# A change to a kernel

A Trainium2 kernel in raw Bass. Each change is traced through the code before it is run; then its result is given, and at the end why.

## The inputs

From the reference program:

~~~python
D_MODEL = 2048
BATCH = 1
SEQ = 256
DEPTH = 1
CHUNK = 64
HEAD_DIM = 64
N_HEADS_SWA = 16
N_KV_SWA = 4
N_HEADS_FOX = 16
WINDOW = 128
WINDOW_CHUNKS = WINDOW // CHUNK
Q_BLOCK = 128
ROPE_THETA = 10000.0
D_FF = 5632
CONV_W = 3
EPS = 1e-5
NEG_INF = -1e30
MIX_WIDTH = (N_HEADS_SWA + N_HEADS_FOX) * HEAD_DIM
SWA_Q = N_HEADS_SWA * HEAD_DIM
SWA_KV = N_KV_SWA * HEAD_DIM
FOX_W = N_HEADS_FOX * HEAD_DIM
IN_SPLITS = (SWA_Q, SWA_KV, SWA_KV, FOX_W, FOX_W, FOX_W, N_HEADS_FOX)
IN_WIDTH = SWA_Q + 2 * SWA_KV + 3 * FOX_W + N_HEADS_FOX
kernel_name = "hymba_swa_sink_fox_convffn"
_drawn_inputs = setup_inputs
def setup_inputs(seed: int = 0) -> dict:
    key = jax.random.key(seed)
    ks = jax.random.split(key, 14)
    f32 = jnp.float32
    x = jax.random.normal(ks[0], (BATCH, SEQ, D_MODEL), f32)
    norm_mix = 1.0 + 0.02 * jax.random.normal(ks[1], (DEPTH, D_MODEL), f32)
    w_in = jax.random.normal(ks[2], (DEPTH, D_MODEL, IN_WIDTH), f32) * D_MODEL ** -0.5
    sinks = 0.5 * jax.random.normal(ks[3], (DEPTH, N_HEADS_SWA), f32)
    b_f = jax.random.uniform(ks[4], (DEPTH, N_HEADS_FOX), f32, 1.0, 5.0)
    w_o = jax.random.normal(ks[5], (DEPTH, MIX_WIDTH, D_MODEL), f32) * MIX_WIDTH ** -0.5
    norm_ffn = 1.0 + 0.02 * jax.random.normal(ks[6], (DEPTH, D_MODEL), f32)
    w_up = jax.random.normal(ks[7], (DEPTH, D_MODEL, 2 * D_FF), f32) * D_MODEL ** -0.5
    conv_w = jax.random.normal(ks[8], (DEPTH, CONV_W, 2 * D_FF), f32) * CONV_W ** -0.5
    conv_b = 0.01 * jax.random.normal(ks[9], (DEPTH, 2 * D_FF), f32)
    w_down = jax.random.normal(ks[10], (DEPTH, D_FF, D_MODEL), f32) * D_FF ** -0.5
    norm_final = 1.0 + 0.02 * jax.random.normal(ks[11], (D_MODEL,), f32)
    return {"x": x, "norm_mix": norm_mix, "w_in": w_in, "sinks": sinks, "b_f": b_f,
            "w_o": w_o, "norm_ffn": norm_ffn, "w_up": w_up, "conv_w": conv_w,
            "conv_b": conv_b, "w_down": w_down, "norm_final": norm_final}
def setup_inputs(seed=0):
    import zlib
    import numpy as np
    out = dict(_drawn_inputs(seed))
    spreads = {}
    factors = {'norm_mix': 5.78, 'sinks': 8.0, 'norm_ffn': 3.85, 'conv_b': 8.0, 'norm_final': 2.909}
    for name, (base, spread) in spreads.items():
        noise = np.random.default_rng([zlib.crc32(name.encode()), seed]).standard_normal(out[name].shape)
        drawn = base * np.exp(spread * noise) if base else spread * noise
        out[name] = __import__('jax').numpy.asarray(drawn.astype(out[name].dtype))
    for name, factor in factors.items():
        out[name] = (out[name] * factor).astype(out[name].dtype)
    return out
~~~

## The kernel

This version passes the check below. Parts that the changes do not touch are left out, as marked.

~~~python
import numpy as np
import concourse.bass as bass
from concourse import mybir
from contextlib import ExitStack
F32 = mybir.dt.float32
R32 = mybir.dt.float32r
ALU = mybir.AluOpType
ACT = mybir.ActivationFunctionType
AX = mybir.AxisListType
P = 128
D = 2048
S = 256
KB = D // P
MT = S // P
HD = 64
NKV = 4
NH = 16
F = 5632
FB = F // P
EPS = 1e-5
QSCALE = HD ** -0.5
COL_QA, COL_KA, COL_VA = 0, 1024, 1280
COL_QF, COL_KF, COL_VF, COL_F = 1536, 2560, 3584, 4608
RING = 4
WARM = 9
LEAD = 3
TILE = 1024
VA_COLS = 256 + NH
SLOT = 4 * VA_COLS
QUADS = 4
UP_STEPS = FB // 2
QUAD_STEPS = 13
UP_DVE_STEPS = 4
GROUPS = D // 512
DOWN_TILES = FB // 2
T_KA = 4
T_QUAD = 8
QUAD_TILES = 16
T_WOA = T_QUAD + QUADS * QUAD_TILES
WOA_UNITS = 3
T_WOB = T_WOA + 4 * WOA_UNITS
WO_UNITS = 8
T_UP = T_WOB + 4 * (WO_UNITS - WOA_UNITS)
UP_TILES = 8
T_DOWN = T_UP + UP_STEPS * UP_TILES
HALF = 768
T_END = T_DOWN + GROUPS * DOWN_TILES
WOA_ORDER = [(u, kt) for kt in (0, 2, 1, 3) for u in range(WOA_UNITS)]
SLOTS_LOOP = {0: ["S0"], 2: ["S1"], 3: ["T0"], 4: ["V0", "S2"], 5: ["T1"], 6: ["V1", "S3"], 7: ["T2"],
              8: ["V2"], 9: ["T3"], 10: ["V3"]}
SLOTS_TAIL = {0: ["S0"], 1: ["S1"], 2: ["S2"], 3: ["T0", "S3"], 4: ["V0", "T1"], 5: ["V1", "T2"],
              6: ["V2", "T3"], 7: ["V3"]}
BIAS_SLOTS = [4, 5, 6, 8, 9, 10, 12, 13]
def at_slot(slots, s, kind):
    return [int(e[1]) for e in slots.get(s, []) if e[0] == kind]
class Steps:
    def __init__(self, eng, sem):
        self.eng, self.sem, self.base, self.k, self.i, self.per = eng, sem, 0, 0, 0, 0
    def loop(self, i, first, per):
        self.base, self.k = self.base + self.k - first * per, 0
        self.i, self.per = i, per
    def end(self, passes_end):
        assert self.k == self.per, f"steps per pass: {self.k}"
        self.base, self.k, self.i, self.per = self.base + passes_end * self.per, 0, 0, 0
    def done(self, ins):
        ins.then_inc(self.sem, 1)
        self.k += 1
    def wait(self):
        self.eng.wait_ge(self.sem, self.i * self.per + (self.base + self.k))
class Sbuf:
    def __init__(self, nc):
        self.nc, self.cursor = nc, (nc.sbuf_base + 63) // 64 * 64
# ... lines 73 to 76 left out
def program(nc, x, norm_mix, w_in, sinks, b_f, w_o, norm_ffn, w_up, conv_w, conv_b, w_down, norm_final,
            ident_c, tri_c, mask_a_c, mask_b_c, cos_c, sin_c, out):
    ctx = ExitStack()
    with ctx:
        sbuf = Sbuf(nc)
        sb = sbuf.place
        def ps(name, shape):
            return ctx.enter_context(nc.psum_tensor(name, shape, F32))
        def sem(name):
            return ctx.enter_context(nc.semaphore(name))
# ... lines 87 to 93 left out
        ident = sb("ident", [P, P])
        ones = sb("ones", [P, P])
        cst = sb("cst", [P, 384])
# ... lines 97 to 115 left out
        cos_r = sb("cos_r", [P, S])
        sin_r = sb("sin_r", [P, S])
        swap = sb("swap", [P, 2, S])
        rope_a = sb("rope_a", [P, 2, S])
        r1b = sb("r1b", [P, S])
        mask_a = sb("mask_a", [P, 384])
        mask_b = sb("mask_b", [P, 384])
        fg = sb("fg", [P, 8, MT, NH])
        nlf_hi = sb("nlf_hi", [P, MT, NH], R32)
        nlf_lo = sb("nlf_lo", [P, MT, NH], R32)
        ident_r = sb("ident_r", [NH, NH], R32)
        nft_hi = sb("nft_hi", [NH, S], R32)
        nft_lo = sb("nft_lo", [NH, S], R32)
        fcum = sb("fcum", [P, MT, NH])
        fq = sb("fq", [P, MT, 4])
        nsink = sb("nsink", [P, MT, NH])
        nsq = sb("nsq", [P, MT, 4])
        stat = sb("stat", [P, 4, 5, 4])
        bf_b = sb("bf_b", [P, NH])
# ... lines 135 to 142 left out
        key_bias = sb("key_bias", [P, NH, 384])
# ... lines 144 to 160 left out
        sc_ps = ps("sc_ps", [P, 2, 512])
        tr_ps = ps("tr_ps", [P, 2, 512])
        pv_ps = ps("pv_ps", [P, 512])
        x_banks = [acc[0][:], acc[2][:], acc[1][:], sc_ps[:, 0], sc_ps[:, 1], tr_ps[:, 0], tr_ps[:, 1], pv_ps[:]]
        d_w = [sem(f"d_w{i}") for i in range(RING)]
        d_x = [sem(f"d_x{i}") for i in range(4)]
        d_id, d_nrm, d_cnv, d_cst, d_gf, d_out = (sem(n) for n in (
            "d_id", "d_nrm", "d_cnv", "d_cst", "d_gf", "d_out"))
        hi_done, lo_done, mm_done = sem("hi_done"), sem("lo_done"), sem("mm_done")
        act_step, dve_step, pool_step = sem("act_step"), sem("dve_step"), sem("pool_step")
        cst_t, cst_c = sem("cst_t"), sem("cst_c")
        x_t, xhi, xlo = sem("x_t"), sem("xhi"), sem("xlo")
        evac_d, evac_a = sem("evac_d"), sem("evac_a")
        ones_s = sem("ones_s")
        rms1_root, rms1_done, diag_done, rms1_ps, r1b_done = (sem(n) for n in (
            "rms1_root", "rms1_done", "diag_done", "rms1_ps", "r1b_done"))
        f_abs, f_ln, nlf_s, fcum_ps, fcum_s, nft_ps, nft_hi_s, nft_lo_s, bias_ps, bias_s = (sem(n) for n in (
            "f_abs", "f_ln", "nlf_s", "fcum_ps", "fcum_s", "nft_ps", "nft_hi_s", "nft_lo_s",
            "bias_ps", "bias_s"))
        tri_s, kta_s, swap_s, krope_s, nsink_s, quad_s = (sem(n) for n in (
            "tri_s", "kta_s", "swap_s", "krope_s", "nsink_s", "quad_s"))
        scores_s, read_s, negmax_s, exp_s, prob_s, pt_ps, pt_s, pv_s, mixhi_s, mixlo_s = (sem(n) for n in (
            "scores_s", "read_s", "negmax_s", "exp_s", "prob_s", "pt_ps", "pt_s", "pv_s", "mixhi_s", "mixlo_s"))
        xcols_s, xt_ps, xts_s, yt_s, ysq_s, yhi_s, ylo_s, yt_ps, ynat_s, ysum_s, y2_ps, y2_root, r2_s = (sem(n) for n in (
            "xcols_s", "xt_ps", "xts_s", "yt_s", "ysq_s", "yhi_s", "ylo_s", "yt_ps", "ynat_s", "ysum_s", "y2_ps",
            "y2_root", "r2_s"))
        pad_s, u_s, c0_s, conv_s, silu_s, gated_s, ghi_s, glo_s = (sem(n) for n in (
            "pad_s", "u_s", "c0_s", "conv_s", "silu_s", "gated_s", "ghi_s", "glo_s"))
        z_s, zsq_s, z_tot, z_root, z_rms, fin_a, fin_d = (sem(n) for n in (
            "z_s", "zsq_s", "z_tot", "z_root", "z_rms", "fin_a", "fin_d"))
        win = w_in[0].rearrange("(t c p) n -> t p c n", p=P, c=4)
        wo = w_o[0].rearrange("(t c p) n -> t p c n", p=P, c=4)
        wup = w_up[0].rearrange("(t c p) n -> t p c n", p=P, c=4)
        wdn = w_down[0].rearrange("(t c p) n -> t p c n", p=P, c=2)
        def narrow(t, slot):
            return t[:, slot, 0:TILE].rearrange("p (c n) -> p c n", c=4)
        def wide(t, slot):
            return t[:, slot, 0:TILE].rearrange("p (c n) -> p c n", c=2)
        def with_gates(t, slot):
            return t[:, slot].rearrange("p (c n) -> p c n", c=4)
        flat = prob[:].rearrange("p a b n -> p (a b n)")
        rows = flat[:, D:D + 5 * P].rearrange("p (j n) -> p j n", j=5)
# ... lines 203 to 212 left out
        def tap(j, b, n=1):
            return cst[:, bass.ds(32 + 88 * j + b, n)]
        block = ctx.enter_context(nc.Block())
        @block.sync
        def _(sp):
            sp.dma_start(rows[0:KB, 0], norm_mix.rearrange("a (b p) -> (a b) p", p=P)).then_inc(d_nrm, 16)
            for c in range(4):
                for m in range(MT):
                    sp.dma_start(nat[:, m, c * 512:(c + 1) * 512],
                                 x[0, m * P:(m + 1) * P, c * 512:(c + 1) * 512]).then_inc(d_x[c], 16)
                sp.dma_start(with_gates(raw, c)[:, :, 0:256], win[c][:, :, COL_VA:COL_VA + 256]).then_inc(d_w[c], 16)
                sp.dma_start(with_gates(raw, c)[:, :, 256:VA_COLS], win[c][:, :, COL_F:COL_F + NH]).then_inc(d_w[c], 16)
            def load(t, slot, dst, src):
                sp.wait_ge(lo_done, t - (RING - 1))
                sp.dma_start(dst, src).then_inc(d_w[slot], 16)
            def load_unit(t, w, col, kts=range(4)):
                for k, kt in enumerate(kts):
# ... lines 230 to 253 left out
        def _(pool):
            pool.memset(ones[:], 1.0).then_inc(ones_s, 1)
            for j in range(3):
                pool.dma_start(rows[0:2 * FB, 1 + j], conv_w[0, j].rearrange("(b p) -> b p", p=P)).then_inc(d_cnv, 16)
            pool.dma_start(rows[0:2 * FB, 4], conv_b.rearrange("a (b p) -> (a b) p", p=P)).then_inc(d_cnv, 16)
            for dst, src in ((cos_t[:], cos_c), (sin_t[:], sin_c), (tri_f[:], tri_c), (mask_a[:], mask_a_c),
                             (mask_b[:], mask_b_c), (nsink[:, 0], sinks[0].partition_broadcast(P)),
                             (nsink[:, 1], sinks[0].partition_broadcast(P)), (bf_b[:], b_f[0].partition_broadcast(P))):
                pool.dma_start(dst, src).then_inc(d_cst, 16)
            for c in range(4):
                pool.wait_ge(d_x[c], 32)
            pool.wait_ge(kta_s, 4)
            pool.wait_ge(evac_a, 1)
            pool.wait_ge(nlf_s, 2)
            pool.wait_ge(fcum_s, 1)
            pool.wait_ge(nsink_s, 1)
            with pool.Fori(0, QUADS) as j:
                pool.wait_ge(mixlo_s, j * 4 + 1)
                pool.tensor_copy(kq[:], kta[:, bass.ds(j, 1), :].rearrange("p a n -> p (a n)"))
                pool.tensor_copy(vq[:], va[:, :, bass.ds(j * HD, HD)])
                pool.tensor_copy(fq[:], fcum[:, :, bass.ds(j * 4, 4)])
                pool.tensor_copy(nsq[:], nsink[:, :, bass.ds(j * 4, 4)]).then_inc(quad_s, 1)
            pool.wait_ge(read_s, 4 * QUADS + 1)
            pool.tensor_copy(xcols[:], nat[:, :, 0:2 * P]).then_inc(xcols_s, 1)
            with pool.Fori(1, WO_UNITS) as u:
                pool.wait_ge(xt_ps, u)
                pool.tensor_copy(xcols[:], nat[:, :, bass.ds(u * 2 * P, 2 * P)]).then_inc(xcols_s, 1)
            pool.wait_ge(mm_done, T_DOWN)
            pool.dma_start(gfin[:], norm_final.partition_broadcast(P)).then_inc(d_gf, 16)
        @block.scalar
        def _(act):
            act.dma_start(ident[:], ident_c).then_inc(d_id, 16)
            act.dma_start(rows[KB:2 * KB, 0], norm_ffn.rearrange("a (b p) -> (a b) p", p=P)).then_inc(d_nrm, 16)
            st = Steps(act, act_step)
            def split_hi(t, slot):
                act.wait_ge(d_w[slot], (t - slot) * (16 // RING) + 32)
                if not (isinstance(t, int) and t < RING):
                    act.wait_ge(mm_done, t - (RING - 1))
                n = SLOT if isinstance(t, int) and t < T_KA else TILE
                act.activation(hi[:, slot, 0:n], raw[:, slot, 0:n], ACT.Copy).then_inc(hi_done, 1)
            act.wait_ge(cst_t, 1)
            act.activation(cst[:, 0:2 * KB], pv_ps[:, 0:2 * KB], ACT.Copy).then_inc(cst_c, 1)
            act.wait_ge(cst_c, 1)
            split_hi(0, 0)
            for c in range(KB):
                act.wait_ge(x_t, c // 2 + 1)
                act.activation(act_hi[:, c], x_banks[c // 2][:, (c % 2) * S:(c % 2 + 1) * S], ACT.Copy,
                               scale=g1[:, c:c + 1]).then_inc(xhi, 1)
                if c in (7, 11):
                    split_hi(c // 4, c // 4)
            def rope_swap(bank, scale):
                for o in range(0, P, 32):
                    i = o ^ 32
                    ins = act.activation(swap[o:o + 32].rearrange("p a n -> p (a n)"), bank[i:i + 32, :], ACT.Copy, scale=scale)
                ins.then_inc(swap_s, 1)
            def values(bank, dst):
                act.activation(dst[:, 0], bank[:, 0:S], ACT.Copy, scale=r1c[:, 0:1])
                act.activation(dst[:, 1], bank[:, S:2 * S], ACT.Copy, scale=r1c[:, 1:2]).then_inc(evac_a, 1)
            split_hi(3, 3)
            act.wait_ge(d_x[3], 32)
# ... lines 314 to 322 left out
            for s in range(4):
# ... lines 324 to 330 left out
                if s == 1:
                    act.wait_ge(f_abs, 1)
                    st.done(act.activation(fg[:, 2], fg[:, 1], ACT.Exp, scale=-1.0))
                    st.wait()
                    act.activation(fg[:, 3], fg[:, 2], ACT.Ln, bias=1.0).then_inc(f_ln, 1)
                if s == 2:
                    act.wait_ge(rms1_ps, 1)
                    act.activation(r1b[:], sc_ps[:, 0, 0:S], ACT.Copy).then_inc(r1b_done, 1)
                if s == 3:
                    act.wait_ge(mm_done, T_KA + 4)
                    rope_swap(acc[1], 1.0)
                    act.wait_ge(fcum_ps, 1)
                    act.activation(fcum[:].rearrange("p a n -> p (a n)"), pv_ps[:, 0:MT * NH], ACT.Copy,
                                   scale=-1.0).then_inc(fcum_s, 1)
                    act.wait_ge(cst_t, 2)
                    act.activation(cst[:, 2 * KB:384], pv_ps[:, 128:480], ACT.Copy).then_inc(cst_c, 1)
                    act.wait_ge(krope_s, 1)
                    for h in range(2):
                        for e in range(2):
                            act.activation(kta[h * 64:h * 64 + 64, e::2, :], rope_b[e * 64:e * 64 + 64],
                                           ACT.Copy).then_inc(kta_s, 1)
            def attention(s, slots, q):
                for p in at_slot(slots, s - 1, "S"):
                    act.wait_ge(negmax_s, q * 4 + (p + 1))
                    for t in range(2):
                        for h in range(2):
                            pr = prob[:, p, h, 0:128] if t == 0 else prob[:, p, h, 128:384]
                            ins = act.activation(pr, pr, ACT.Exp, bias=stat[:, p, 0, 2 * t + h:2 * t + h + 1],
                                                 accum_out=stat[:, p, 1, 2 * t + h:2 * t + h + 1])
                    if p < 2:
                        ins = act.activation(stat[:, p, 3], stat[:, p, 2], ACT.Exp)
                    ins.then_inc(exp_s, 1)
                for e in slots.get(s, []):
                    p = int(e[1])
                    if e[0] == "T":
                        act.wait_ge(pt_ps, q * 4 + (p + 1))
                        act.activation(prob_t[:, p % 2], tr_ps[:, :, 0:384], ACT.Copy).then_inc(pt_s, 1)
                    if e[0] == "V":
                        act.wait_ge(pv_s, q * 4 + (p + 1))
                        chunk = q * 2 + (p if p < 2 else 8 + p - 2)
                        act.activation(mix_hi[:, bass.ds(chunk, 1), :].rearrange("p a n -> p (a n)"), pv_ps[:, 0:S],
                                       ACT.Copy).then_inc(mixhi_s, 1)
            def quad(j, attend):
                for s in range(QUAD_TILES):
                    split_hi(j * QUAD_TILES + (T_QUAD + s + LEAD), (s + LEAD) % RING)
                    if s == 4:
                        act.wait_ge(mm_done, j * QUAD_TILES + (T_QUAD + 4))
                        act.wait_ge(krope_s, j + 1)
                        rope_swap(acc[0], QSCALE)
                    if s == 15:
                        act.wait_ge(mm_done, j * QUAD_TILES + (T_QUAD + 16))
                        values(acc[1], vf)
                    if attend:
                        attention(s, SLOTS_LOOP, j - 1)
                    elif s == 1:
                        act.wait_ge(nft_ps, 1)
                        act.activation(nft_hi[:], sc_ps[0:NH, 1, 0:S], ACT.Copy).then_inc(nft_hi_s, 1)
                        act.activation(ident_r[:], ident[0:NH, 0:NH], ACT.Copy).then_inc(nft_hi_s, 1)
            quad(0, False)
            with act.Fori(1, QUADS) as j:
                quad(j, True)
            def take_xt(u):
                act.wait_ge(xt_ps, u + 1)
                if not (isinstance(u, int) and u == 0):
                    act.wait_ge(yt_s, u)
                act.activation(xts[:].rearrange("p a n -> p (a n)"), sc_ps[:, 0], ACT.Copy).then_inc(xts_s, 1)
            def after_y(u, par):
                act.wait_ge(yt_s, u + 1)
# ... lines 399 to 401 left out
                for b in range(2):
                    act.activation(act_hi[:, bass.ds(u * 2 + b, 1), :].rearrange("p a n -> p (a n)"), yt[:, par, b],
                                   ACT.Copy, scale=cst[:, bass.ds(u * 2 + (KB + b), 1)]).then_inc(yhi_s, 1)
            def take_ynat(u):
                act.wait_ge(yt_ps, u + 1)
                act.activation(nat[:, :, bass.ds(u * 256, 256)], sc_ps[:, 1].rearrange("p (m n) -> p m n", m=2),
                               ACT.Copy).then_inc(ynat_s, 1)
            for s in range(4 * WOA_UNITS):
                split_hi(T_WOA + s + LEAD, (s + LEAD) % RING)
# ... lines 411 to 431 left out
            def up_step(i, first):
                for s in range(UP_TILES):
# ... lines 434 to 436 left out
                    if first and s == 1:
                        act.wait_ge(y2_ps, 1)
                        act.activation(ysq[:, 0], pv_ps[:, 0:S], ACT.Sqrt, bias=eps, scale=1.0 / D).then_inc(y2_root, 1)
                    if s in (3, 7):
                        v = s // 4
# ... lines 442 to 450 left out
                    if s == 7:
                        for b in range(2):
                            act.wait_ge(gated_s, i * 2 + (b + 1))
                            act.activation(g_hi[:, bass.ds(i * 2 + b, 1), :].rearrange("p a n -> p (a n)"), silu[:, b],
                                           ACT.Copy).then_inc(ghi_s, 1)
            up_step(0, True)
            with act.Fori(1, UP_STEPS) as i:
# ... lines 458 to 478 left out
            for h in range(2):
                act.wait_ge(fin_d, 2 * h + 1)
                c0, c1 = (0, 2 * HALF) if h == 0 else (2 * HALF, D)
                act.dma_start(out[0, P:2 * P, c0:c1], nat[:, 1, c0:c1]).then_inc(d_out, 16)
        @block.vector
        def _(dve):
            st = Steps(dve, dve_step)
            def split_lo(t, slot):
                dve.wait_ge(hi_done, t + 1)
                n = SLOT if isinstance(t, int) and t < T_KA else TILE
                dve.tensor_tensor(lo[:, slot, 0:n], raw[:, slot, 0:n], hi[:, slot, 0:n].bitcast(F32),
                                  ALU.subtract).then_inc(lo_done, 1)
            dve.memset(small[:, 90:91], 0.0).then_inc(read_s, 1)
            dve.memset(small[:, 91:92], 0.0).then_inc(mixlo_s, 1)
            dve.memset(small[:, 92:93], 0.0).then_inc(z_s, 4)
            dve.memset(eps, EPS).then_inc(pad_s, 1)
            dve.wait_ge(cst_c, 1)
            split_lo(0, 0)
            for c in range(KB):
                dve.wait_ge(xhi, c // 2 * 2 + 2)
                dve.scalar_tensor_tensor(act_lo[:, c], x_banks[c // 2][:, (c % 2) * S:(c % 2 + 1) * S], g1[:, c:c + 1],
                                         act_hi[:, c].bitcast(F32), ALU.mult, ALU.subtract).then_inc(xlo, 1)
                if c in (7, 11):
                    split_lo(c // 4, c // 4)
            split_lo(3, 3)
            dve.wait_ge(d_cst, 128)
            dve.tensor_scalar(nsink[:], nsink[:], -1.0, None, ALU.mult).then_inc(nsink_s, 1)
            dve.tensor_copy(tri[:], tri_f[:]).then_inc(tri_s, 1)
            split_lo(4, 0)
            split_lo(5, 1)
# ... lines 509 to 512 left out
            for m in range(MT):
                dve.tensor_scalar(diag[:, m], ident[:], r1c[:, m:m + 1], None, ALU.mult).then_inc(diag_done, 1)
            split_lo(6, 2)
            def rope(bank, scale, tmp):
                dve.scalar_tensor_tensor(tmp[:], bank[:].rearrange("p (a n) -> p a n", a=2), scale,
                                         cos_r[:].unsqueeze(1).broadcast_to([P, 2, S]), ALU.mult, ALU.mult).then_inc(evac_d, 1)
            def rope_rest(dst, tmp):
                st.done(dve.tensor_tensor(swap[:], swap[:], sin_r[:].unsqueeze(1).broadcast_to([P, 2, S]), ALU.mult))
                st.wait()
                return dve.tensor_tensor(dst[:], tmp[:], swap[:], ALU.add)
            for s in range(4):
                split_lo(T_KA + s + LEAD, (s + LEAD) % RING)
                if s == 1:
# ... lines 526 to 529 left out
                    st.wait()
                    dve.scalar_tensor_tensor(fg[:, 1], fg[:, 0], -1.0, fg[:, 0], ALU.mult, ALU.max).then_inc(f_abs, 1)
                    st.done(dve.tensor_scalar(fg[:, 4], fg[:, 0], 0.0, None, ALU.min))
                    dve.wait_ge(f_ln, 1)
                    st.wait()
                    st.done(dve.tensor_tensor(fg[:, 5], fg[:, 3], fg[:, 4], ALU.subtract))
                    st.wait()
                    dve.tensor_copy(nlf_hi[:], fg[:, 5]).then_inc(nlf_s, 1)
                    dve.wait_ge(nlf_s, 1)
                    dve.tensor_tensor(nlf_lo[:], fg[:, 5], nlf_hi[:].bitcast(F32), ALU.subtract).then_inc(nlf_s, 1)
                if s == 2:
                    dve.wait_ge(r1b_done, 1)
# ... lines 542 to 550 left out
            def attention(s, slots, q):
                for p in at_slot(slots, s - 1, "S"):
                    dve.wait_ge(exp_s, q * 4 + (p + 1))
                    if p < 2:
                        st.done(dve.tensor_tensor(stat[:, p, 1], stat[:, p, 1], stat[:, p, 3], ALU.add))
                        st.wait()
                    st.done(dve.reciprocal(stat[:, p, 4], stat[:, p, 1]))
                    st.wait()
                    for t in range(2):
                        for h in range(2):
                            pr = prob[:, p, h, 0:128] if t == 0 else prob[:, p, h, 128:384]
                            ins = dve.tensor_scalar(pr, pr, stat[:, p, 4, 2 * t + h:2 * t + h + 1], None, ALU.mult)
                    ins.then_inc(prob_s, 1)
                for e in slots.get(s, []):
                    p = int(e[1])
                    if e[0] == "S":
                        dve.wait_ge(scores_s, q * 4 + (p + 1))
                        if p < 2:
                            ins = dve.tensor_tensor(prob[:, p], sc_ps[:, :, 0:384],
                                                    mask_a[:].unsqueeze(1).broadcast_to([P, 2, 384]), ALU.add)
                        else:
                            bias = key_bias[:, bass.ds(q * 4, 4), :]
                            for t in range(2):
                                for h in range(2):
                                    c0, c1 = (0, 128) if t == 0 else (128, 384)
                                    i = (p - 2) * 2 + h
                                    ins = dve.scalar_tensor_tensor(prob[:, p, h, c0:c1], sc_ps[:, h, c0:c1],
                                                                   fq[:, t, i:i + 1], bias[:, i, c0:c1], ALU.add, ALU.add)
                        ins.then_inc(read_s, 1)
                        dve.wait_ge(read_s, q * 4 + (p + 2))
                        for t in range(2):
                            c0, c1 = (0, 128) if t == 0 else (128, 384)
                            ins = dve.tensor_reduce(stat[:, p, 0, 2 * t:2 * t + 2], prob[:, p, :, c0:c1], AX.X, ALU.max,
                                                    negate=True)
                            if p < 2:
                                st.done(ins)
                        if p < 2:
                            st.wait()
                            nsv = nsq[:, :, 2 * p:2 * p + 2]
                            mv = stat[:, p, 0].rearrange("p (t h) -> p t h", t=2)
                            st.done(dve.tensor_tensor(mv, mv, nsv, ALU.min))
                            st.wait()
                            ins = dve.tensor_tensor(stat[:, p, 2].rearrange("p (t h) -> p t h", t=2), mv, nsv, ALU.subtract)
                        ins.then_inc(negmax_s, 1)
                    if e[0] == "V":
                        dve.wait_ge(mixhi_s, q * 4 + (p + 1))
                        chunk = q * 2 + (p if p < 2 else 8 + p - 2)
                        mh = mix_hi[:, bass.ds(chunk, 1), :].rearrange("p a n -> p (a n)").bitcast(F32)
                        dve.tensor_tensor(mix_lo[:, bass.ds(chunk, 1), :].rearrange("p a n -> p (a n)"), pv_ps[:, 0:S], mh,
                                          ALU.subtract).then_inc(mixlo_s, 1)
            def quad(j, attend):
                for s in range(QUAD_TILES):
                    split_lo(j * QUAD_TILES + (T_QUAD + s + LEAD), (s + LEAD) % RING)
                    if s == 5:
                        dve.wait_ge(mm_done, j * QUAD_TILES + (T_QUAD + 4))
                        dve.wait_ge(swap_s, j + 2)
                        rope(acc[0], QSCALE, rope_a)
                    if s == 9:
                        dve.wait_ge(evac_d, j * 3 + 2)
                        rope_rest(qa, rope_a).then_inc(krope_s, 1)
                    if s in (8, 12):
                        dve.wait_ge(mm_done, j * QUAD_TILES + (T_QUAD + s))
                        bank, dst, scale = (acc[1], kf, 1.0) if s == 8 else (acc[0], qf, QSCALE)
                        dve.scalar_tensor_tensor(dst[:], bank[:].rearrange("p (a n) -> p a n", a=2), scale,
                                                 r1b[:].unsqueeze(1).broadcast_to([P, 2, S]), ALU.mult,
                                                 ALU.mult).then_inc(evac_d, 1)
                    if attend:
                        if s == 0:
                            dve.wait_ge(quad_s, j)
                        attention(s, SLOTS_LOOP, j - 1)
                    elif s == 1:
                        dve.wait_ge(nft_hi_s, 1)
                        dve.tensor_tensor(nft_lo[:], sc_ps[0:NH, 1, 0:S], nft_hi[:].bitcast(F32),
                                          ALU.subtract).then_inc(nft_lo_s, 1)
                    elif s in BIAS_SLOTS:
                        n = BIAS_SLOTS.index(s)
                        if n == 0:
                            dve.wait_ge(kta_s, 4)
                        dve.wait_ge(bias_ps, n + 1)
                        rows2 = tr_ps[:, n % 2].rearrange("p (h k) -> p h k", h=2)
                        for c0, c1 in ((0, 128), (128, 384)):
                            ins = dve.tensor_tensor(key_bias[:, 2 * n:2 * n + 2, c0:c1], rows2[:, :, 0:c1 - c0],
                                                    mask_b[:, c0:c1].unsqueeze(1).broadcast_to([P, 2, c1 - c0]), ALU.add)
                        ins.then_inc(bias_s, 1)
            quad(0, False)
            with dve.Fori(1, QUADS) as j:
                st.loop(j, 1, QUAD_STEPS)
                quad(j, True)
                st.end(QUADS)
            def make_y(u, par, bank):
# ... lines 641 to 643 left out
                dve.tensor_tensor(yt[:, par].rearrange("p a n -> p (a n)"), bank[:], xts[:].rearrange("p a n -> p (a n)"),
                                  ALU.add).then_inc(yt_s, 1)
                dve.wait_ge(yt_s, u + 1)
                dve.wait_ge(ysq_s, u + 1)
                if not (isinstance(u, int) and u == 0):
                    dve.wait_ge(ysum_s, u)
                dve.tensor_tensor(ysum[:], ysum[:], ysq[:], ALU.add).then_inc(ysum_s, 1)
                for b in range(2):
                    dve.wait_ge(yhi_s, u * 2 + (b + 1))
# ... lines 653 to 749 left out
            dve.wait_ge(zsq_s, GROUPS)
            dve.tensor_reduce(tot3, ss3, AX.X, ALU.add).then_inc(z_tot, 1)
            dve.wait_ge(z_root, 1)
            dve.reciprocal(r3, root3).then_inc(z_rms, 1)
# ... lines 754 to 759 left out
        def _(pe):
# ... lines 761 to 764 left out
            pe.wait_ge(d_nrm, 32)
            pe.transpose(pv_ps[:, 0:2 * KB], rows[0:2 * KB, 0, :], ident[0:2 * KB, 0:2 * KB]).then_inc(cst_t, 1)
            def turn_x_pair(pr):
                pe.wait_ge(d_x[pr // 2], 32)
                if pr == 7:
                    pe.wait_ge(cst_c, 1)
                for b in range(2):
                    for m in range(MT):
                        o = b * S + m * P
                        c = 2 * pr + b
                        ins = pe.transpose(x_banks[pr][:, o:o + P], nat[:, m, c * P:(c + 1) * P], ident[:])
                ins.then_inc(x_t, 1)
            for pr in range(4):
                turn_x_pair(pr)
            def mm3(dst, a_hi, a_lo, b_hi, b_lo, start=False):
                pe.matmul(dst, a_hi, b_hi, start=start, stop=False, skip_group_check=True)
                pe.matmul(dst, a_hi, b_lo, start=False, stop=False, skip_group_check=True)
                return pe.matmul(dst, a_lo, b_hi, start=False, stop=True, skip_group_check=True)
            def features(t, slot, bank, kt, a_hi, a_lo, first):
                pe.wait_ge(lo_done, t + 1)
                wh, wl = narrow(hi, slot), narrow(lo, slot)
                for c in range(4):
                    for b in range(2):
                        ins = mm3(bank[:, b * S:(b + 1) * S], wh[:, c, b * P:(b + 1) * P], wl[:, c, b * P:(b + 1) * P],
                                  a_hi[:, 4 * kt + c], a_lo[:, 4 * kt + c], start=first and c == 0 and b == 0)
                ins.then_inc(mm_done, 1)
# ... lines 791 to 800 left out
            for kt in range(4):
                pe.wait_ge(lo_done, kt + 1)
                wh, wl = with_gates(hi, kt), with_gates(lo, kt)
                for c in range(4):
                    k = 4 * kt + c
                    pe.wait_ge(xlo, k + 1 if k else 4)
                    for m, bank in enumerate((acc[0], acc[2])):
                        ins = mm3(bank[:, 0:VA_COLS], act_hi[:, k, m * P:(m + 1) * P],
                                  act_lo[:, k, m * P:(m + 1) * P], wh[:, c], wl[:, c], start=k == 0)
                    if kt < 2 and c == 1:
                        turn_x_pair(2 * kt + 4)
                        turn_x_pair(2 * kt + 5)
                ins.then_inc(mm_done, 1)
            for kt in range(4):
                features(T_KA + kt, kt, acc[1], kt, act_hi, act_lo, kt == 0)
                if kt == 2:
                    pe.wait_ge(ones_s, 1)
                    pe.wait_ge(diag_done, 2)
                    for m in range(MT):
                        ins = pe.matmul(sc_ps[:, 0, m * P:(m + 1) * P], ones[:], diag[:, m], start=True, stop=True)
                    ins.then_inc(rms1_ps, 1)
                if kt == 3:
                    pe.wait_ge(nlf_s, 2)
                    pe.wait_ge(tri_s, 1)
                    for m in range(MT):
                        for k in range(m + 1):
                            t0 = 0 if k == m else P
                            for n, part in enumerate((nlf_hi, nlf_lo)):
                                ins = pe.matmul(pv_ps[:, m * NH:(m + 1) * NH], tri[:, t0:t0 + P], part[:, k],
                                                start=m == 0 and k == 0 and n == 0, stop=True, skip_group_check=True)
                    ins.then_inc(fcum_ps, 1)
                if kt == 3:
                    pe.wait_ge(d_cnv, 64)
                    pe.wait_ge(fcum_s, 1)
                    for j in range(4):
                        ins = pe.transpose(pv_ps[:, 128 + 88 * j:216 + 88 * j], rows[0:88, 1 + j, :], ident[0:88, 0:88])
                    ins.then_inc(cst_t, 1)
            def attention(s, slots, q):
                for e in slots.get(s, []):
                    p = int(e[1])
                    if e[0] == "S":
                        if p == 0:
                            pe.wait_ge(quad_s, q + 1)
                            pe.wait_ge(evac_a, q + 2)
                            pe.wait_ge(evac_d, q * 3 + 4)
                        pe.wait_ge(read_s, q * 4 + (p + 1))
                        for c0, c1, qs, n in ((0, 128, 0, 128), (128, 384, 128, 256)):
                            for h in range(2):
                                half = slice(h * HD, (h + 1) * HD)
                                qv, kv = (qa[half, p], kq[half]) if p < 2 else (qf[half, p - 2], kf[half, p - 2])
                                ins = pe.matmul(sc_ps[:, h, c0:c1], qv[:, qs:qs + 128], kv[:, 0:n], start=c0 == 0,
                                                stop=True, skip_group_check=True)
                        ins.then_inc(scores_s, 1)
                    if e[0] == "T":
                        pe.wait_ge(prob_s, q * 4 + (p + 1))
                        for h in range(2):
                            for c in range(3):
                                ins = pe.transpose(tr_ps[:, h, c * P:(c + 1) * P], prob[:, p, h, c * P:(c + 1) * P], ident[:])
                        ins.then_inc(pt_ps, 1)
                    if e[0] == "V":
                        pe.wait_ge(pt_s, q * 4 + (p + 1))
                        pe.wait_ge(mixlo_s, q * 4 + (p + 1))
                        for h in range(2):
                            i = (p - 2) * 2 + h
                            v = vq[:] if p < 2 else vf[:, :, i * HD:(i + 1) * HD]
                            half = slice(h * HD, (h + 1) * HD)
                            pe.matmul(pv_ps[half, 0:S], v[:, 0], prob_t[:, p % 2, h, 0:S], start=True, stop=False,
                                      skip_group_check=True)
                            ins = pe.matmul(pv_ps[half, P:S], v[:, 1], prob_t[:, p % 2, h, S:384], start=False, stop=True,
                                            skip_group_check=True)
                        ins.then_inc(pv_s, 1)
            def quad(j, attend):
                for s in range(QUAD_TILES):
                    n, kt = divmod(s, 4)
                    if kt == 0:
                        if n == 0:
                            if attend:
                                pe.wait_ge(evac_d, j * 3 + 1)
                            else:
                                pe.wait_ge(evac_a, 1)
                        if n == 1:
                            if attend:
                                pe.wait_ge(evac_a, j + 1)
                            else:
                                pe.wait_ge(swap_s, 1)
                                pe.wait_ge(evac_d, 1)
                        if n == 2:
                            pe.wait_ge(swap_s, j + 2)
                            pe.wait_ge(evac_d, j * 3 + 2)
                        if n == 3:
                            pe.wait_ge(evac_d, j * 3 + 3)
                    t = j * QUAD_TILES + (T_QUAD + s)
                    if n < 3:
                        features(t, kt, acc[n % 2], kt, act_hi, act_lo, kt == 0)
                    else:
                        tokens(t, kt, acc[1], kt, kt == 0)
                    if attend:
                        attention(s, SLOTS_LOOP, j - 1)
                    elif s == 1:
                        for n, c0, c1 in ((0, 0, S), (1, P, S)):
                            ins = pe.matmul(sc_ps[0:NH, 1, c0:c1], fg[:, 5, n], tri_f[:, 0:c1 - c0], start=n == 0,
                                            stop=n == 1, skip_group_check=True)
                        ins.then_inc(nft_ps, 1)
                    elif s in BIAS_SLOTS:
                        n = BIAS_SLOTS.index(s)
                        if n == 0:
                            pe.wait_ge(nft_lo_s, 1)
                            pe.wait_ge(nft_hi_s, 2)
                        if n > 1:
                            pe.wait_ge(bias_s, n - 1)
                        for h in range(2):
                            pick = ident_r[:, 2 * n + h:2 * n + h + 1].broadcast_to([NH, P])
                            pe.matmul(tr_ps[:, n % 2, h * S:(h + 1) * S], pick, nft_hi[:], start=h == 0, stop=False,
                                      skip_group_check=True)
                            ins = pe.matmul(tr_ps[:, n % 2, h * S:(h + 1) * S], pick, nft_lo[:], start=False, stop=True,
                                            skip_group_check=True)
                        ins.then_inc(bias_ps, 1)
            quad(0, False)
            with pe.Fori(1, QUADS) as j:
                quad(j, True)
            def turn_x(u):
                pe.wait_ge(xcols_s, u + 1)
                for b in range(2):
# ... lines 924 to 1004 left out
def constants():
# ... lines 1006 to 1010 left out
    q, k = np.arange(P)[:, None], np.arange(S)[None, :]
    def mask(valid):
        both = np.concatenate([valid(q, k[:, :P]), valid(q + P, k)], axis=1)
        return np.where(both, 0.0, -1e30).astype(np.float32)
    return {
        "ident_c": np.eye(P, dtype=np.float32),
        "tri_c": np.concatenate([tri, np.ones((P, P), np.float32)], axis=1),
        "mask_a_c": mask(lambda q, k: (q // 64 - k // 64 >= 0) & (q // 64 - k // 64 <= 1)),
        "mask_b_c": mask(lambda q, k: k <= q),
        "cos_c": np.concatenate([cos] * 4),
        "sin_c": np.concatenate([-sin, sin] * 2),
    }
NAMES = ("x", "norm_mix", "w_in", "sinks", "b_f", "w_o", "norm_ffn", "w_up", "conv_w", "conv_b", "w_down", "norm_final")
def kernel(**inputs):
    import concourse.bacc as bacc
# ... lines 1026 to 1029 left out
    args = [nc.dram_tensor(name, a.shape, mybir.dt.from_np(a.dtype), kind="ExternalInput").ap()
            for name, a in arrays.items()]
    result = nc.dram_tensor("result", (1, S, D), F32, kind="ExternalOutput").ap()
# ... lines 1033 to 1035 left out
~~~

## The check

Each version is built for the chip and then run in the instruction-level simulator with its race detector on. The run must end, and the outputs must be finite and agree with the reference within bounds. A version can fail by a data race, a semaphore race, a deadlock, NaN or inf, wrong values, a read of memory that it has not written, or a refusal by the build. The simulator fills memory that was never written with NaN and refuses most reads of bytes that still belong to an earlier tile.

## Change 1, to the kernel above

~~~diff
--- before.py
+++ after.py
@@ -50,7 +50,8 @@
               8: ["V2"], 9: ["T3"], 10: ["V3"]}
 SLOTS_TAIL = {0: ["S0"], 1: ["S1"], 2: ["S2"], 3: ["T0", "S3"], 4: ["V0", "T1"], 5: ["V1", "T2"],
               6: ["V2", "T3"], 7: ["V3"]}
-BIAS_SLOTS = [4, 5, 6, 8, 9, 10, 12, 13]
+X_THEN = [3, 11, 15]
+BIAS_SLOTS = [7, 10, 11, 13]
 def at_slot(slots, s, kind):
     return [int(e[1]) for e in slots.get(s, []) if e[0] == kind]
 class Steps:
@@ -119,13 +120,11 @@
         rope_a = sb("rope_a", [P, 2, S])
         r1b = sb("r1b", [P, S])
         mask_a = sb("mask_a", [P, 384])
-        mask_b = sb("mask_b", [P, 384])
+        mask_b = sb("mask_b", [P, P])
         fg = sb("fg", [P, 8, MT, NH])
         nlf_hi = sb("nlf_hi", [P, MT, NH], R32)
         nlf_lo = sb("nlf_lo", [P, MT, NH], R32)
-        ident_r = sb("ident_r", [NH, NH], R32)
-        nft_hi = sb("nft_hi", [NH, S], R32)
-        nft_lo = sb("nft_lo", [NH, S], R32)
+        nft = sb("nft", [NH, S])
         fcum = sb("fcum", [P, MT, NH])
         fq = sb("fq", [P, MT, 4])
         nsink = sb("nsink", [P, MT, NH])
@@ -164,6 +163,7 @@
         x_banks = [acc[0][:], acc[2][:], acc[1][:], sc_ps[:, 0], sc_ps[:, 1], tr_ps[:, 0], tr_ps[:, 1], pv_ps[:]]
         d_w = [sem(f"d_w{i}") for i in range(RING)]
         d_x = [sem(f"d_x{i}") for i in range(4)]
+        d_bias = [sem(f"d_bias{i}") for i in range(4)]
         d_id, d_nrm, d_cnv, d_cst, d_gf, d_out = (sem(n) for n in (
             "d_id", "d_nrm", "d_cnv", "d_cst", "d_gf", "d_out"))
         hi_done, lo_done, mm_done = sem("hi_done"), sem("lo_done"), sem("mm_done")
@@ -174,9 +174,9 @@
         ones_s = sem("ones_s")
         rms1_root, rms1_done, diag_done, rms1_ps, r1b_done = (sem(n) for n in (
             "rms1_root", "rms1_done", "diag_done", "rms1_ps", "r1b_done"))
-        f_abs, f_ln, nlf_s, fcum_ps, fcum_s, nft_ps, nft_hi_s, nft_lo_s, bias_ps, bias_s = (sem(n) for n in (
-            "f_abs", "f_ln", "nlf_s", "fcum_ps", "fcum_s", "nft_ps", "nft_hi_s", "nft_lo_s",
-            "bias_ps", "bias_s"))
+        f_abs, f_ln, nlf_s, fcum_ps, fcum_s, nft_ps, nft_s, nft_out, bias_s = (sem(n) for n in (
+            "f_abs", "f_ln", "nlf_s", "fcum_ps", "fcum_s", "nft_ps", "nft_s", "nft_out",
+            "bias_s"))
         tri_s, kta_s, swap_s, krope_s, nsink_s, quad_s = (sem(n) for n in (
             "tri_s", "kta_s", "swap_s", "krope_s", "nsink_s", "quad_s"))
         scores_s, read_s, negmax_s, exp_s, prob_s, pt_ps, pt_s, pv_s, mixhi_s, mixlo_s = (sem(n) for n in (
@@ -188,6 +188,7 @@
             "pad_s", "u_s", "c0_s", "conv_s", "silu_s", "gated_s", "ghi_s", "glo_s"))
         z_s, zsq_s, z_tot, z_root, z_rms, fin_a, fin_d = (sem(n) for n in (
             "z_s", "zsq_s", "z_tot", "z_root", "z_rms", "fin_a", "fin_d"))
+        nft_dram = nc.dram_tensor("nft_dram", (NH, S), F32).ap()
         win = w_in[0].rearrange("(t c p) n -> t p c n", p=P, c=4)
         wo = w_o[0].rearrange("(t c p) n -> t p c n", p=P, c=4)
         wup = w_up[0].rearrange("(t c p) n -> t p c n", p=P, c=4)
@@ -216,10 +217,17 @@
         @block.sync
         def _(sp):
             sp.dma_start(rows[0:KB, 0], norm_mix.rearrange("a (b p) -> (a b) p", p=P)).then_inc(d_nrm, 16)
-            for c in range(4):
+            def load_x(c):
                 for m in range(MT):
                     sp.dma_start(nat[:, m, c * 512:(c + 1) * 512],
                                  x[0, m * P:(m + 1) * P, c * 512:(c + 1) * 512]).then_inc(d_x[c], 16)
+            load_x(0)
+            for c in range(4):
+                if c == 0:
+                    load_x(1)
+                if c == 1:
+                    load_x(2)
+                    load_x(3)
                 sp.dma_start(with_gates(raw, c)[:, :, 0:256], win[c][:, :, COL_VA:COL_VA + 256]).then_inc(d_w[c], 16)
                 sp.dma_start(with_gates(raw, c)[:, :, 256:VA_COLS], win[c][:, :, COL_F:COL_F + NH]).then_inc(d_w[c], 16)
             def load(t, slot, dst, src):
@@ -267,6 +275,12 @@
             pool.wait_ge(nlf_s, 2)
             pool.wait_ge(fcum_s, 1)
             pool.wait_ge(nsink_s, 1)
+            pool.wait_ge(nft_s, 1)
+            pool.dma_start(nft_dram, nft[:]).then_inc(nft_out, 16)
+            pool.wait_ge(nft_out, 16)
+            for n in range(4):
+                pool.dma_start(key_bias[:, 4 * n:4 * n + 4, P:384],
+                               nft_dram[4 * n:4 * n + 4].partition_broadcast(P)).then_inc(d_bias[n], 16)
             with pool.Fori(0, QUADS) as j:
                 pool.wait_ge(mixlo_s, j * 4 + 1)
                 pool.tensor_copy(kq[:], kta[:, bass.ds(j, 1), :].rearrange("p a n -> p (a n)"))
@@ -294,13 +308,12 @@
             act.wait_ge(cst_t, 1)
             act.activation(cst[:, 0:2 * KB], pv_ps[:, 0:2 * KB], ACT.Copy).then_inc(cst_c, 1)
             act.wait_ge(cst_c, 1)
-            split_hi(0, 0)
             for c in range(KB):
                 act.wait_ge(x_t, c // 2 + 1)
                 act.activation(act_hi[:, c], x_banks[c // 2][:, (c % 2) * S:(c % 2 + 1) * S], ACT.Copy,
                                scale=g1[:, c:c + 1]).then_inc(xhi, 1)
-                if c in (7, 11):
-                    split_hi(c // 4, c // 4)
+                if c in X_THEN:
+                    split_hi(X_THEN.index(c), X_THEN.index(c))
             def rope_swap(bank, scale):
                 for o in range(0, P, 32):
                     i = o ^ 32
@@ -342,8 +355,6 @@
                     act.wait_ge(fcum_ps, 1)
                     act.activation(fcum[:].rearrange("p a n -> p (a n)"), pv_ps[:, 0:MT * NH], ACT.Copy,
                                    scale=-1.0).then_inc(fcum_s, 1)
-                    act.wait_ge(cst_t, 2)
-                    act.activation(cst[:, 2 * KB:384], pv_ps[:, 128:480], ACT.Copy).then_inc(cst_c, 1)
                     act.wait_ge(krope_s, 1)
                     for h in range(2):
                         for e in range(2):
@@ -384,8 +395,9 @@
                         attention(s, SLOTS_LOOP, j - 1)
                     elif s == 1:
                         act.wait_ge(nft_ps, 1)
-                        act.activation(nft_hi[:], sc_ps[0:NH, 1, 0:S], ACT.Copy).then_inc(nft_hi_s, 1)
-                        act.activation(ident_r[:], ident[0:NH, 0:NH], ACT.Copy).then_inc(nft_hi_s, 1)
+                        act.activation(nft[:], sc_ps[0:NH, 1, 0:S], ACT.Copy).then_inc(nft_s, 1)
+                        act.wait_ge(cst_t, 2)
+                        act.activation(cst[:, 2 * KB:384], pv_ps[:, 128:480], ACT.Copy).then_inc(cst_c, 1)
             quad(0, False)
             with act.Fori(1, QUADS) as j:
                 quad(j, True)
@@ -493,13 +505,12 @@
             dve.memset(small[:, 92:93], 0.0).then_inc(z_s, 4)
             dve.memset(eps, EPS).then_inc(pad_s, 1)
             dve.wait_ge(cst_c, 1)
-            split_lo(0, 0)
             for c in range(KB):
                 dve.wait_ge(xhi, c // 2 * 2 + 2)
                 dve.scalar_tensor_tensor(act_lo[:, c], x_banks[c // 2][:, (c % 2) * S:(c % 2 + 1) * S], g1[:, c:c + 1],
                                          act_hi[:, c].bitcast(F32), ALU.mult, ALU.subtract).then_inc(xlo, 1)
-                if c in (7, 11):
-                    split_lo(c // 4, c // 4)
+                if c in X_THEN:
+                    split_lo(X_THEN.index(c), X_THEN.index(c))
             split_lo(3, 3)
             dve.wait_ge(d_cst, 128)
             dve.tensor_scalar(nsink[:], nsink[:], -1.0, None, ALU.mult).then_inc(nsink_s, 1)
@@ -569,6 +580,7 @@
                             ins = dve.tensor_tensor(prob[:, p], sc_ps[:, :, 0:384],
                                                     mask_a[:].unsqueeze(1).broadcast_to([P, 2, 384]), ALU.add)
                         else:
+                            dve.wait_ge(bias_s, 4)
                             bias = key_bias[:, bass.ds(q * 4, 4), :]
                             for t in range(2):
                                 for h in range(2):
@@ -618,20 +630,13 @@
                         if s == 0:
                             dve.wait_ge(quad_s, j)
                         attention(s, SLOTS_LOOP, j - 1)
-                    elif s == 1:
-                        dve.wait_ge(nft_hi_s, 1)
-                        dve.tensor_tensor(nft_lo[:], sc_ps[0:NH, 1, 0:S], nft_hi[:].bitcast(F32),
-                                          ALU.subtract).then_inc(nft_lo_s, 1)
                     elif s in BIAS_SLOTS:
                         n = BIAS_SLOTS.index(s)
-                        if n == 0:
-                            dve.wait_ge(kta_s, 4)
-                        dve.wait_ge(bias_ps, n + 1)
-                        rows2 = tr_ps[:, n % 2].rearrange("p (h k) -> p h k", h=2)
-                        for c0, c1 in ((0, 128), (128, 384)):
-                            ins = dve.tensor_tensor(key_bias[:, 2 * n:2 * n + 2, c0:c1], rows2[:, :, 0:c1 - c0],
-                                                    mask_b[:, c0:c1].unsqueeze(1).broadcast_to([P, 2, c1 - c0]), ALU.add)
-                        ins.then_inc(bias_s, 1)
+                        dve.wait_ge(d_bias[n], 16)
+                        kb = key_bias[:, 4 * n:4 * n + 4, :]
+                        mask = mask_b[:].unsqueeze(1).broadcast_to([P, 4, P])
+                        dve.tensor_tensor(kb[:, :, 0:P], kb[:, :, P:2 * P], mask, ALU.add)
+                        dve.tensor_tensor(kb[:, :, 2 * P:384], kb[:, :, 2 * P:384], mask, ALU.add).then_inc(bias_s, 1)
             quad(0, False)
             with dve.Fori(1, QUADS) as j:
                 st.loop(j, 1, QUAD_STEPS)
@@ -807,10 +812,10 @@
                     for m, bank in enumerate((acc[0], acc[2])):
                         ins = mm3(bank[:, 0:VA_COLS], act_hi[:, k, m * P:(m + 1) * P],
                                   act_lo[:, k, m * P:(m + 1) * P], wh[:, c], wl[:, c], start=k == 0)
-                    if kt < 2 and c == 1:
-                        turn_x_pair(2 * kt + 4)
-                        turn_x_pair(2 * kt + 5)
                 ins.then_inc(mm_done, 1)
+                if kt == 0:
+                    for pr in range(4, 8):
+                        turn_x_pair(pr)
             for kt in range(4):
                 features(T_KA + kt, kt, acc[1], kt, act_hi, act_lo, kt == 0)
                 if kt == 2:
@@ -829,12 +834,6 @@
                                 ins = pe.matmul(pv_ps[:, m * NH:(m + 1) * NH], tri[:, t0:t0 + P], part[:, k],
                                                 start=m == 0 and k == 0 and n == 0, stop=True, skip_group_check=True)
                     ins.then_inc(fcum_ps, 1)
-                if kt == 3:
-                    pe.wait_ge(d_cnv, 64)
-                    pe.wait_ge(fcum_s, 1)
-                    for j in range(4):
-                        ins = pe.transpose(pv_ps[:, 128 + 88 * j:216 + 88 * j], rows[0:88, 1 + j, :], ident[0:88, 0:88])
-                    ins.then_inc(cst_t, 1)
             def attention(s, slots, q):
                 for e in slots.get(s, []):
                     p = int(e[1])
@@ -901,20 +900,11 @@
                             ins = pe.matmul(sc_ps[0:NH, 1, c0:c1], fg[:, 5, n], tri_f[:, 0:c1 - c0], start=n == 0,
                                             stop=n == 1, skip_group_check=True)
                         ins.then_inc(nft_ps, 1)
-                    elif s in BIAS_SLOTS:
-                        n = BIAS_SLOTS.index(s)
-                        if n == 0:
-                            pe.wait_ge(nft_lo_s, 1)
-                            pe.wait_ge(nft_hi_s, 2)
-                        if n > 1:
-                            pe.wait_ge(bias_s, n - 1)
-                        for h in range(2):
-                            pick = ident_r[:, 2 * n + h:2 * n + h + 1].broadcast_to([NH, P])
-                            pe.matmul(tr_ps[:, n % 2, h * S:(h + 1) * S], pick, nft_hi[:], start=h == 0, stop=False,
-                                      skip_group_check=True)
-                            ins = pe.matmul(tr_ps[:, n % 2, h * S:(h + 1) * S], pick, nft_lo[:], start=False, stop=True,
-                                            skip_group_check=True)
-                        ins.then_inc(bias_ps, 1)
+                        pe.wait_ge(d_cnv, 64)
+                        pe.wait_ge(fcum_s, 1)
+                        for k in range(4):
+                            ins = pe.transpose(pv_ps[:, 128 + 88 * k:216 + 88 * k], rows[0:88, 1 + k, :], ident[0:88, 0:88])
+                        ins.then_inc(cst_t, 1)
             quad(0, False)
             with pe.Fori(1, QUADS) as j:
                 quad(j, True)
@@ -1016,7 +1006,7 @@
         "ident_c": np.eye(P, dtype=np.float32),
         "tri_c": np.concatenate([tri, np.ones((P, P), np.float32)], axis=1),
         "mask_a_c": mask(lambda q, k: (q // 64 - k // 64 >= 0) & (q // 64 - k // 64 <= 1)),
-        "mask_b_c": mask(lambda q, k: k <= q),
+        "mask_b_c": mask(lambda q, k: k <= q)[:, :P].copy(),
         "cos_c": np.concatenate([cos] * 4),
         "sin_c": np.concatenate([-sin, sin] * 2),
     }
~~~

### Trace

**Step 1, inventory.**
- Constants: `X_THEN = [3, 11, 15]`; `BIAS_SLOTS` becomes four slots, 7, 10, 11, 13.
- SBUF: `mask_b` is [P, P]; `nft` [16, 256] F32 replaces `ident_r`, `nft_hi`, `nft_lo`.
- Semaphores: four `d_bias`, plus `nft_s` and `nft_out`; `nft_hi_s`, `nft_lo_s`, `bias_ps` go. DRAM `nft_dram` is added.
- SP: x loads are reordered among the w_in loads.
- Pool: `nft` goes to DRAM, then four broadcast loads fill `key_bias[..., P:384]`.
- ACT/DVE: tile 0 is split after c=3, tile 1 after 11, tile 2 after 15. The second `cst` copy moves to quad 0, s=1.
- DVE: `wait_ge(bias_s, 4)` before a fox score; the bias is built from two masked adds.
- PE: x pairs 4 to 7 all follow kt=0; the conv transposes move to quad 0, s=1; the pick matmuls go.
- `mask_b_c` is cut to its first 128 columns.

**Step 2, names and SP order.** The tuple has nine names and nine strings: f_abs, f_ln, nlf_s, fcum_ps, fcum_s, nft_ps, nft_s, nft_out, bias_s. SP issues x0, x1, w0, x2, x3, w1, w2, w3. Each `d_x[c]` still gets 2*16=32 and each `d_w[c]` gets 32. `load(4, ...)` waits for `lo_done` 1, which follows the `d_w[0]` wait for 32, so a third increment of `d_w[0]` cannot meet that wait. SBUF shrinks by 512 bytes-plus a partition, so space does not tighten.

**Step 3, can the prologue deadlock?** PE turns pairs 0 to 3, so `x_t`=4. ACT does c=0..3 (`x_t` 1, 2), then `split_hi(0, 0)`: `hi_done`=1. DVE at c=2,3 waits for `xhi` 4, makes `xlo`=4, then `split_lo(0, 0)`: `lo_done`=1. ACT goes on to c=7 with `x_t` 4 and stops at c=8 for `x_t` 5. PE kt=0 needs `lo_done` 1 and `xlo` 4, both met without c=8. It then turns pairs 4 to 7; pair 7's `cst_c` 1 was reached at the start. ACT finishes c=8..11, `hi_done` 2; DVE `lo_done` 2; PE kt=1 asks for `lo_done` 2 and `xlo` 5..8. After c=15 both reach 3, kt=2 runs with `xlo` 9..12. Tile 3 brings 4 for kt=3. No cycle is present.

**Step 4, do banks clash there?** kt=0 writes acc[0] and acc[2], which hold x pairs 0 and 1. `pe.wait_ge(xlo, k + 1 if k else 4)` holds until DVE has read c=0..3, and DVE ran behind `xhi`, so ACT had read them too. Meanwhile ACT and DVE may read pairs 2 and 3 in acc[1] and sc_ps bank 0, other banks. Pairs 4 to 7 go to sc_ps bank 1, both tr_ps banks and pv_ps. The pv_ps reader, the first `cst` copy, is covered by `cst_c`. Their `first_mm` effect stays in their own banks, so the acc groups keep their written bits, as the Trainium skill's PSUM page gives the zero region.

**Step 5, the moved conv transposes.** In quad 0, s=1, PE has issued `features(9, ...)`, then two nft matmuls into sc_ps bank 1, then waits for `d_cnv` 64 and `fcum_s` 1. `fcum_s` comes from ACT after reading pv_ps columns 0:32, in the earlier loop at s=3; that needs only `fcum_ps`. So the bank is free. Columns 128+88*3..480 end at 480, inside 512. ACT then waits for `nft_ps` 1 and `cst_t` 2 and copies 352 columns to `cst[:, 32:384]`. ACT sits after `split_hi(12, 0)`, which waits for `mm_done` 9, reached by PE's tile 8 before s=1. No loop of waits.

Does anyone overwrite `rows` meanwhile? It lies in `prob`, whose next printed writer is DVE's S0 in quad 1, behind `scores_s` from later PE work. Does pv_ps get rewritten before the ACT read? Its next write is V0 in quad 1, behind `pt_s`, incremented by ACT later in its strict FIFO. Uses of `cst` above column 32 lie in up_step, left out, after all quads. PE's loop variable is `k`, so `n` and `kt` are not damaged.

**Step 6, the DRAM trip.** ACT writes `nft` and increments `nft_s`. Pool waits for it, issues the store with `nft_out`, and waits for 16 before four loads. The DMA page of the Trainium skill asks exactly for that completion wait between dependent DMAs. Each load n has its own `d_bias[n]`, so no partial increments mix. Shapes: source `nft_dram[4n:4n+4]` broadcast is [128, 4, 256]; destination `key_bias[:, 4n:4n+4, P:384]` is [128, 4, 256]. Both dtypes are F32, with a contiguous last dim, and PSUM is not touched.

**Step 7, is key_bias free when the DMA writes it?** The removed DVE `wait_ge(kta_s, 4)` suggests the buffer shares bytes with something ACT reads when filling `kta`. The placement lines are left out. Pool has `pool.wait_ge(kta_s, 4)` before the loads, plus `nlf_s` 2, `fcum_s`, `evac_a`. Suppose `tri_f` shares too: its last printed reader is the nft matmul, whose `nft_ps` precedes `nft_s`. Earlier DVE work up to the k rope precedes `krope_s` 1, hence `kta_s`. The PE diag matmuls precede `r1b_done`, on the same chain. All printed readers are covered.

**Step 8, bias values.** For n=0, DVE at s=7 waits for `d_bias[0]` 16. The old layout was columns 0:128 = row[0:128] + causal mask, 128:256 = row[0:128] + mask of queries 128..255 (all zero), 256:384 = row[128:256] + mask. New: 0:P takes kb[P:2P] + mask; P:2P stays plain; 2P:384 adds the same mask, since k<=q is unchanged when both shift by 128. Heads 4n..4n+3 match rows 4n..4n+3; n=3 covers 12..15. The second add shares no bytes with the first, so no dependence between neighbours exists. The old path's hi plus lo split gave the same fp32 row, now carried whole.

**Step 9, consumption.** Four increments of `bias_s` come in quad 0; the fox score waits for 4 and never sees more. It is first met in quad 1, when all four have been issued. The increment sits on each second add; DVE's strict FIFO puts each first add before it. Slots 7, 10, 11, 13 do not displace rope work at 5 and 9 or the `kf` and `qf` work at 8 and 12, which have their own `if`s. Pool's delay before `quad_s` 1 cannot stop ACT from reaching `nft_s`.

**Step 10, sc_ps and tr_ps after the removals.** The sc_ps bank 1 reader is now ACT only. PE's first S0 waits for `quad_s` 1, which follows `nft_s`, so the read is finished. tr_ps was last read by DVE at c=13 of x; T0 waits for `prob_s`. Both removed handshakes had no other printed waiter.

**Step 11, weighing.** No printed line yields a race, a cycle or a wrong value. The riskiest new access is the broadcast DMA into `key_bias` over possibly shared bytes; `pool.wait_ge(kta_s, 4)` with `pool.wait_ge(nft_s, 1)` closes it. What remains is in the unseen placement and a hidden wait on `cst_c`. The forecast is that the version passes.

Verdict before the run: it passes the check (chance of passing: 84 in 100).

### Result

The version passed the check.

## Why change 1 passed

A near version failed with a semaphore race:

~~~text
SemaphoreRace: DVE (I-2114) waits for semaphore $141 d_bias >= 16, which can be met by Pool (I-808) (incremented it to 16) and also by Pool (I-811) (incremented it to 64): on hardware the wait may pass after either.
~~~

From that version to this one:

~~~diff
--- before.py
+++ after.py
@@ -164,4 +164,5 @@
         d_w = [sem(f"d_w{i}") for i in range(RING)]
         d_x = [sem(f"d_x{i}") for i in range(4)]
+        d_bias = [sem(f"d_bias{i}") for i in range(4)]
         d_id, d_nrm, d_cnv, d_cst, d_gf, d_out = (sem(n) for n in (
             "d_id", "d_nrm", "d_cnv", "d_cst", "d_gf", "d_out"))
@@ -174,7 +175,7 @@
         rms1_root, rms1_done, diag_done, rms1_ps, r1b_done = (sem(n) for n in (
             "rms1_root", "rms1_done", "diag_done", "rms1_ps", "r1b_done"))
-        f_abs, f_ln, nlf_s, fcum_ps, fcum_s, nft_ps, nft_s, nft_out, d_bias, bias_s = (sem(n) for n in (
+        f_abs, f_ln, nlf_s, fcum_ps, fcum_s, nft_ps, nft_s, nft_out, bias_s = (sem(n) for n in (
             "f_abs", "f_ln", "nlf_s", "fcum_ps", "fcum_s", "nft_ps", "nft_s", "nft_out",
-            "d_bias", "bias_s"))
+            "bias_s"))
         tri_s, kta_s, swap_s, krope_s, nsink_s, quad_s = (sem(n) for n in (
             "tri_s", "kta_s", "swap_s", "krope_s", "nsink_s", "quad_s"))
@@ -280,5 +281,5 @@
             for n in range(4):
                 pool.dma_start(key_bias[:, 4 * n:4 * n + 4, P:384],
-                               nft_dram[4 * n:4 * n + 4].partition_broadcast(P)).then_inc(d_bias, 16)
+                               nft_dram[4 * n:4 * n + 4].partition_broadcast(P)).then_inc(d_bias[n], 16)
             with pool.Fori(0, QUADS) as j:
                 pool.wait_ge(mixlo_s, j * 4 + 1)
@@ -632,5 +633,5 @@
                     elif s in BIAS_SLOTS:
                         n = BIAS_SLOTS.index(s)
-                        dve.wait_ge(d_bias, 16 * n + 16)
+                        dve.wait_ge(d_bias[n], 16)
                         kb = key_bias[:, 4 * n:4 * n + 4, :]
                         mask = mask_b[:].unsqueeze(1).broadcast_to([P, 4, P])
~~~

The riskiest place is the wait in front of each masked add on `key_bias`. Pool issues four broadcast loads back to back with no wait between them. DVE wants load n before it handles heads 4n to 4n+3. Here load n ends in `.then_inc(d_bias[n], 16)` and DVE does `dve.wait_ge(d_bias[n], 16)`, so only one DMA can meet each wait.

The near version used one `d_bias` for all four, with `dve.wait_ge(d_bias, 16 * n + 16)`. Its message says the wait for 16 (I-2114) can be met by I-808, which took the count to 16, and also by I-811, which took it to 64. The DMA page gives the deciding rule: engines finish independently, each adds its own +1, and with two DMAs in flight on one semaphore the later one's early increments can fill the count. `key_bias` rows could then be read before load 0 has landed.

The other new transfer is kept in order by `pool.wait_ge(nft_out, 16)` between the store to `nft_dram` and the loads that read it. The bytes of `key_bias` are taken after `pool.wait_ge(kta_s, 4)`, which stands in for the DVE wait that was removed. Whether those bytes are shared is not printed.

On a chip. No chip run of this version is shown, and a pass in the simulator leaves that open.

The trace in hindsight. Step 6 decided it: one `d_bias[n]` per load, and a completion wait before the dependent loads. Some wordings are false or loose. Step 2, "shrinks by 512 bytes-plus": `mask_b` gives 1024 bytes, `ident_r` 64 and one [16, 256] buffer 1024, 2112 in all before any padding. Step 5, "needs only `fcum_ps`": ACT first passes `act.wait_ge(mm_done, T_KA + 4)` and `rope_swap`; harmless. Step 10, "Both removed handshakes": three semaphores go, `nft_hi_s`, `nft_lo_s`, `bias_ps`. Step 5 names S0 for `prob`, but `rows` covers columns 2048 to 2687, written from p = 2. Step 7 rests on left-out placement and a guess about `tri_f`; the pass finds no conflict there in the simulator.

To carry over. When a change issues several DMAs without waits between them and a consumer waits for each in turn, check that every in-flight DMA has its own semaphore, since a staged count on a shared one can be met by a later DMA.
